# A change to a kernel

A Trainium2 kernel in raw Bass. Each change is traced through the code before it is run; then its result is given, and at the end why.

## The inputs

From the reference program:

~~~python
D_MODEL = 1024
BATCH = 1
SEQ = 256
DEPTH = 2
N_MIXERS = 2
N_SELF_HEADS = 12
N_MEM_HEADS = 4
HEAD_DIM = 64
SELF_WIDTH = N_SELF_HEADS * HEAD_DIM
MEM_WIDTH = N_MEM_HEADS * HEAD_DIM
MIX_WIDTH = SELF_WIDTH + MEM_WIDTH
N_MEM = 256
D_FF = -(-8 * D_MODEL // (3 * 256)) * 256
FOX_Q_BLOCK = 128
MOBA_BLOCK = 256
MOBA_TOPK = 3
MOBA_Q_CHUNK = 32
N_FOX_LAYERS = (DEPTH + 1) // 2
N_MOBA_LAYERS = DEPTH // 2
FOX_PROJ = 3 * SELF_WIDTH + N_SELF_HEADS + MEM_WIDTH
MOBA_PROJ = 3 * SELF_WIDTH + MEM_WIDTH
NEG = -1e30
RMS_EPS = 1e-6
DEPTH_2 = 1
CHUNK = 64
Q_BLOCK = 128
EPS = 1e-6
MLA_HEADS = 8
QK_NOPE = 64
QK_ROPE = 32
QK_HEAD = QK_NOPE + QK_ROPE
V_HEAD = 64
Q_LORA = 256
KV_LORA = 128
ROPE_THETA = 10000.0
LRU_WIDTH = 1024
LRU_BLOCKS = 8
LRU_BW = LRU_WIDTH // LRU_BLOCKS
CONV_WIDTH = 4
LRU_C = 8.0
PEER_HEADS = 8
N_KEYS = 128
N_EXPERTS = N_KEYS * N_KEYS
PEER_DKEY = 256
PEER_HALF = PEER_DKEY // 2
PEER_TOPK = 16
TOKEN_BLOCK = 128
_drawn_inputs = setup_inputs
def setup_inputs(seed=0):
    out = dict(first_inputs(seed))
    for name, value in second_inputs(seed + 1).items():
        if name != "x":
            out[name + "_2"] = value
    return out
def setup_inputs(seed=0):
    import zlib
    import numpy as np
    out = dict(_drawn_inputs(seed))
    spreads = {}
    factors = {'norm_mix': 3.374,
     'norm_mem': 8.0,
     'b_ada_2': 2.693,
     'norm1_g_2': 8.0,
     'q_a_norm_g_2': 8.0,
     'kv_a_norm_g_2': 8.0,
     'q_norm_g_2': 8.0,
     'k_norm_g_2': 8.0,
     'conv_b_2': 5.206,
     'b_rg_2': 30.474,
     'b_ig_2': 21.498,
     'norm2_g_2': 44.634}
    for name, (base, spread) in spreads.items():
        noise = np.random.default_rng([zlib.crc32(name.encode()), seed]).standard_normal(out[name].shape)
        drawn = base * np.exp(spread * noise) if base else spread * noise
        out[name] = __import__('jax').numpy.asarray(drawn.astype(out[name].dtype))
    for name, factor in factors.items():
        out[name] = (out[name] * factor).astype(out[name].dtype)
    return out
~~~

## The kernel

This version passes the check below. Parts that the changes do not touch are left out, as marked.

~~~python
from contextlib import ExitStack
import numpy as np
import concourse.bass as bass
from concourse import mybir
P = 128
T = 256
NB = T // P
D = 1024
KC = D // P
FF = 2816
NF = FF // P
HEADS = 12
ITEMS = 32
DH = 64
QKH = 96
NOPE, ROPE = 64, 32
MH = 8
LAG = 3
RING = 6
ADA_SLOTS = 3
ADA_FF0 = ADA_SLOTS * (NF - 4) // 2
SPLITS = 3
DMAU = 2
EXPK = 16
GROUPS = 16
ROWS = GROUPS * EXPK
JOIN_ROWS = 256
JOINS = 2 * 128 * 128 // JOIN_ROWS
UNDER_WAY = 3
SLOTS = 8
JOINT = (1, 4, 7)
V_LAG = 6
NO_ROW = float(1 << 20)
NKEYS = 128
NEG = -1e30
EPS = 1e-6
LRU_C = 8.0
F32 = mybir.dt.float32
F32R = mybir.dt.float32r
U32 = mybir.dt.uint32
I32 = mybir.dt.int32
ALU = mybir.AluOpType
ACT = mybir.ActivationFunctionType
# ... lines 44 to 62 left out
def stream_order():
    order = []
    for layer in range(2):
        at, gate = LAYER_AT[layer], 1 - layer
        first = {"q": at + 4 + gate, "k": at + 10 + gate, "v": at + 16 + gate, "qm": at + 22 + gate, "wo": at + 24 + gate}
        order += list(range(at, at + 4 + gate))
        order += [first[kind] + c for kind, c, _ in FUSED]
# ... lines 70 to 90 left out
    steps, at = [], 0
# ... lines 92 to 100 left out
LAT_AT = sum(LAYER_TILES) + 2 * PAIRS + 2 * (KC + 3 * NF)
# ... lines 102 to 113 left out
LX_TAKEN = sum(LAYER_TILES) + 3
# ... lines 115 to 135 left out
def two_blocks(nc, wstream, x_t, mem_t, cols, const, head_gains, c_rows, positions, w_krope, w_uq, w_ukv,
               w_rg, w_ig, sub_keys, w_ada, expert_u, expert_v, out):
    with ExitStack() as ctx:
# ... lines 139 to 143 left out
        def sem(name):
            return ctx.enter_context(nc.semaphore(name))
# ... lines 146 to 211 left out
        subk = sb("subk", [P, 16, NKEYS])
# ... lines 213 to 215 left out
        adat = sb("adat", [P, ADA_SLOTS])
# ... lines 217 to 235 left out
        hs8 = sb("hs8", [P, 4, 16])
        spl = sb("spl", [P, 5, 8])
        QQ = [(ada if j < 8 else latw)[:, (j % 8) * T:(j % 8 + 1) * T] for j in range(16)]
        S = mid[:, 0:4096]
        side = [attn[:, 2048 + a * D:2048 + (a + 1) * D] for a in range(2)]
        side += [late[:, 4096 + a * D:4096 + (a + 1) * D] for a in range(4)]
        side += [mid[:, 2048 + a * D:2048 + (a + 1) * D] for a in range(2)]
        side += [MEM[:, 4 * a:4 * a + 4, :].rearrange("p c t -> p (c t)") for a in range(2)]
        XNAT = ring[:, 0:2048].rearrange("p (b d) -> p b d", b=NB)
        G2 = ring[:, 2048:3072]
        DGATE = soft[:, 4 * T:8 * T]
        DIAG = wrg[:, :, :]
        expert_uv = nc.dram_tensor("expert_uv", (NKEYS * NKEYS, 2 * D), F32).ap()
        UV = [t[:, 2 * D * s:2 * D * (s + 1)]
              for t, s in ((attn, 0), (attn, 2), (attn, 3), (late, 0), (late, 1), (attn, 1), (late, 2), (late, 3))]
        tk = SQ[:, :, :].rearrange("p c t -> p (c t)")
        TK2, CAND, CAND2 = (tk[:, a * T:(a + 1) * T] for a in range(1, 4))
        small = tk[:, 1024:1536]
        EQ = soft[:, KC * 2 * (P + 1):KC * 2 * (P + 1) + 2 * T]
        PROD = tk[:, 1536:2048]
        pk_i = sb("pk_i", [P, 112], U32)
        idx = sb("idx", [P, 3, EXPK], U32)
        idx_v = sb("idx_v", [P, SLOTS], U32)
        no_row = sb("no_row", [P, SLOTS])
        dot = sb("dot", [P, 2, EXPK])
# ... lines 261 to 263 left out
        prob = sb("prob", [P, 2, EXPK])
        best2 = sb("best2", [P, 2, EXPK])
# ... lines 266 to 288 left out
        ada_landed = [sem(f"ada_landed{s}") for s in range(ADA_SLOTS)]
# ... lines 290 to 302 left out
        sums_set, pair_sums, root, mean_ready, diag_set, spread, rs_copied = (
            sem("sums_set"), sem("pair_sums"), sem("root"), sem("mean_ready"), sem("diag_set"), sem("spread"), sem("rs_copied"))
# ... lines 305 to 317 left out
        odd_squared = sem("odd_squared")
        lat_made, lat_scaled = sem("lat_made"), sem("lat_scaled")
        hsq_ready, hstd_ready, qk_normed = sem("hsq_ready"), sem("hstd_ready"), sem("qk_normed")
        lam_ready, sp_exp, sp_ln, sp_ready = sem("lam_ready"), sem("sp_exp"), sem("sp_ln"), sem("sp_ready")
        conv_ready, decay_ready, one_m_ready, root_ready, rec_ready = (
            sem("conv_ready"), sem("decay_ready"), sem("one_m_ready"), sem("root_ready"), sem("rec_ready"))
        y_ready, g2diag = sem("y_ready"), sem("g2diag")
        idx_ready, best_ready, gexp_ready, prob_ready, dot_ready, gelu_ready, w_ready = (
            sem("idx_ready"), sem("best_ready"), sem("gexp_ready"), sem("prob_ready"), sem("dot_ready"), sem("gelu_ready"),
            sem("w_ready"))
        topk_step = sem("topk_step")
        query_landed = [sem(f"query_landed{k}") for k in range(SIDE // 2)]
        rows_joined, joined_beside = [sem(f"rows_joined{k}") for k in range(UNDER_WAY)], sem("joined_beside")
        row_landed = [sem(f"row_landed{k}") for k in range(SLOTS)]
        v_landed = [row_landed[k] if k in JOINT else sem(f"v_landed{k}") for k in range(SLOTS)]
        tokens_marked, rows_picked = sem("tokens_marked"), sem("rows_picked")
        h2_ready = sem("h2_ready")
        diag_ready, row_used = sem("diag_ready"), sem("row_used")
        half_summed = sem("half_summed")
        result_ready, stored = sem("result_ready"), sem("stored")
        def counts():
            awaited, made = {}, {}
            def due(s, k=1):
                awaited[s.name] = awaited.get(s.name, 0) + k
                return awaited[s.name]
            def one(s, k=1):
                made[s.name] = made.get(s.name, 0) + k
# ... lines 345 to 374 left out
        def masks_by(layer, g):
            return mask_base[layer] + g + 1
        def low_heads(layer, pair):
            return HL[:, pair, :] if layer < 2 else MEMH[:, 4 + pair, :]
        def keys_of(pair, b):
            return T if pair >= 6 else P * (b + 1)
        def two(t, g, nk):
            return t[:, 2 * (g % 2):2 * (g % 2) + 2, 0:nk]
        def score_banks(nk):
            return PS[:, 4:6, 0:nk]
        def halves(bank, nk):
            return PS[:, bank, :].rearrange("p (s t) -> p s t", s=2)[:, :, 0:nk]
        def separate(rows):
            return rows // SLOTS * (SLOTS - len(JOINT)) + sum(k not in JOINT for k in range(rows % SLOTS))
        def joint(i):
            return i % SLOTS in JOINT
        def orders():
            weighed, spread = {}, {}
            for i in range(ROWS + SLOTS):
                r = i if joint(i) else i - SLOTS
                if 0 <= r < ROWS:
                    weighed[r] = len(weighed) + 1
                for r in (i, i + 1 - SLOTS):
                    if 0 <= r < ROWS and joint(r) == (r == i):
                        spread[r] = len(spread) + 1
            return weighed, spread
        weighed_by, spread_by = orders()
        first_weighed = [min(range(b * ROWS // 2, (b + 1) * ROWS // 2), key=weighed_by.get) for b in range(2)]
        last_weighed = [max(range(b * ROWS // 2, (b + 1) * ROWS // 2), key=weighed_by.get) for b in range(2)]
        block = ctx.enter_context(nc.Block())
        @block.sync
        def _(sp):
            order = stream_order()
            def unit_rows(a, i=None):
                if i is None:
                    return wstream[a // DMAU][:, (a % DMAU) * D:(a % DMAU + 1) * D]
                return wstream[bass.ds(i * (RING // DMAU) + a // DMAU, 1)].rearrange("o p e -> (o p) e")[
                    :, (a % DMAU) * D:(a % DMAU + 1) * D]
            def load(u, a, i=None):
                sp.dma_start(ring[:, (u % RING) * D:(u % RING + 1) * D], unit_rows(a, i)).then_inc(unit_landed[u % RING], 16)
            for layer in range(2):
# ... lines 416 to 448 left out
            sp.wait_ge(result_ready, 1)
            sp.dma_start(out[0], XNAT[:, 0, :]).then_inc(stored, 16)
            for g in range(2):
                sp.wait_ge(result_ready, g + 2)
                sp.dma_start(out[1][:, g * 512:(g + 1) * 512], XNAT[:, 1, g * 512:(g + 1) * 512]).then_inc(stored, 16)
            sp.wait_ge(stored, 16 * 3)
        @block.gpsimd
        def _(gp):
            gp.wait_ge(unit_landed[RING - 1], 16)
            for dst, src in ((cs, c_rows), (gains[:], head_gains), (pos_i[:], positions), (wkr[:], w_krope)):
                gp.dma_start(dst, src).then_inc(setup_loaded, 16)
            joined, paced = [0], [0]
            def join_rows(count):
                for c in range(joined[0], joined[0] + count):
                    table, half = ((expert_u, slice(0, D)), (expert_v, slice(D, 2 * D)))[c % 2]
                    rows = slice(c // 2 * JOIN_ROWS, (c // 2 + 1) * JOIN_ROWS)
                    k, nth = paced[0] % UNDER_WAY, paced[0] // UNDER_WAY
                    if nth:
                        gp.wait_ge(rows_joined[k], 16 * nth)
                    gp.dma_start(expert_uv[rows, half], table[rows, :]).then_inc(rows_joined[k], 16)
                    paced[0] += 1
                joined[0] += count
            def ada_and_rows(first, end):
                at = joined[0]
                with gp.Fori(first, end) as i:
                    for s in range(ADA_SLOTS):
                        gp.wait_ge(ada_used, i * ADA_SLOTS + (s + 1 - ADA_SLOTS))
                        gp.dma_start(ada_parts[s],
                                     w_ada[bass.ds(i * ADA_SLOTS + s, 1)].rearrange("o p e -> (o p) e")
                                     ).then_inc(ada_landed[s], 16)
                        if s < 2:
                            table, half = ((expert_u, slice(0, D)), (expert_v, slice(D, 2 * D)))[s]
                            rows = bass.ds(i * JOIN_ROWS + (at // 2 - first) * JOIN_ROWS, JOIN_ROWS)
                            gp.dma_start(expert_uv[rows, half], table[rows, :]).then_inc(joined_beside, 16)
                joined[0] += 2 * (end - first)
            for s in range(ADA_SLOTS):
                gp.dma_start(ada_parts[s], w_ada[s]).then_inc(ada_landed[s], 16)
            turns = 1 + ADA_FF0 // ADA_SLOTS
            join_rows(26)
            ada_and_rows(1, turns)
            join_rows(30)
            ada_and_rows(turns, 48 // ADA_SLOTS)
            join_rows(12)
            gp.wait_ge(down_done, 2 * NF)
            for dst, src in ((wuq, w_uq), (wukv, w_ukv), (wrg[:], w_rg), (wig[:], w_ig)):
                gp.dma_start(dst, src).then_inc(latent_loaded, 16)
            join_rows(30)
            assert joined[0] == JOINS
            gp.wait_ge(split_begun, WA_AT)
            gp.dma_start(subk[:], sub_keys).then_inc(keys_loaded, 16)
            freed_by_query = {5: 4, 6: 6, 7: 8}
            def row(i):
                n, k = i // EXPK, i % EXPK
                if i == 0:
                    gp.wait_ge(joined_beside, 16 * (JOINS - paced[0]))
                    for j in range(UNDER_WAY):
                        gp.wait_ge(rows_joined[j], 16 * (paced[0] // UNDER_WAY + (j < paced[0] % UNDER_WAY)))
                    gp.wait_ge(idx_ready, 1)
                elif i == EXPK // 2 or k == 0:
                    gp.wait_ge(idx_ready, n + 2)
                if i in freed_by_query:
                    gp.wait_ge(query_made, freed_by_query[i])
                s = i % SLOTS
                at = bass.IndirectOffsetOnAxis(ap=idx[:, n % 3, k:k + 1], axis=0)
                if s in JOINT:
                    if i >= SLOTS:
                        gp.wait_ge(row_used, weighed_by[i - SLOTS])
                    gp.indirect_dma_start(UV[s], None, expert_uv, at).then_inc(row_landed[s], 16)
                else:
                    if i >= SLOTS:
                        gp.wait_ge(dot_ready, i - SLOTS + 1)
                    gp.indirect_dma_start(UV[s][:, 0:D], None, expert_u, at).then_inc(row_landed[s], 16)
            def row_v(i):
                s = i % SLOTS
                if s in JOINT:
                    return
                gp.wait_ge(rows_picked, separate(i + 1))
                if i >= SLOTS:
                    gp.wait_ge(row_used, weighed_by[i - SLOTS])
                gp.indirect_dma_start(UV[s][:, D:2 * D], None, expert_v,
                                      bass.IndirectOffsetOnAxis(ap=idx_v[:, s:s + 1], axis=0),
                                      bounds_check=NKEYS * NKEYS - 1, oob_is_err=False).then_inc(v_landed[s], 16)
            for i in range(ROWS + V_LAG):
                if i < ROWS:
                    row(i)
                if i >= V_LAG:
                    row_v(i - V_LAG)
        @block.tensor
        def _(pe):
            due, one, own = counts()
            free = {}
# ... lines 540 to 580 left out
            def split_wide(bank, u, i, x, hi_waits=None, lo_waits=None):
                pe.wait_ge(hi_ready, u + 1 if i is None else i * RING + (u + 1))
                for k in range(KC):
# ... lines 584 to 586 left out
                    mm = pe.matmul(PS[:, bank, :].rearrange("p (s t) -> p s t", s=2), hi_of(u)[:, k * P:(k + 1) * P],
                                   x[:, :, k, :], start=(k == 0), stop=(k == KC - 1), skip_group_check=True)
# ... lines 589 to 591 left out
                for k in range(KC):
                    mm = pe.matmul(PS[:, bank, 0:T], lo_of(u)[:, k * P:(k + 1) * P], x[:, 0, k, :], start=False,
                                   stop=(k == KC - 1), skip_group_check=True)
# ... lines 595 to 599 left out
            def pair_half(bank, u, half, x):
                if half == 0:
# ... lines 602 to 605 left out
                for b in range(NB):
                    for q in range(4):
                        k = 4 * half + q
                        whi, wlo = (w[:, q * T:(q + 1) * T] for w in (hi_of(u), lo_of(u)))
                        for x, w in ((xh, whi), (xh, wlo), (xl, whi)):
                            first = b == 0 and q == 0 and w is whi and x is xh
                            mm = pe.matmul(PS[:, bank, b * T:(b + 1) * T], x[:, k, b * P:(b + 1) * P], w,
                                           start=first and half == 0, stop=(k == KC - 1 and x is xl), skip_group_check=True)
                            if first:
                                mm.then_inc(split_begun, 1)
                if half:
# ... lines 617 to 637 left out
            def group_scores(layer, g):
# ... lines 639 to 650 left out
                rows = [slice(DH * hh, DH * hh + DH) if layer < 2 else slice(0, QKH) for hh in range(2)]
                for hh, r in enumerate(rows):
# ... lines 653 to 657 left out
                for hh, r in enumerate(rows):
# ... lines 659 to 693 left out
            def out_part(bank, u, chunks, first=False, last=False, signal=False):
                pe.wait_ge(hi_ready, u + 1)
                for w, heads in ((hi_of(u), HH), (lo_of(u), HH), (hi_of(u), HL)):
                    if first is False:
                        pe.wait_ge(units_begun, u + 1)
                    for k in chunks:
                        mm = pe.matmul(PS[:, bank, 0:T], w[:, k * P:(k + 1) * P], heads[:, k, :],
                                       start=first, stop=last and heads is HL and k == chunks[-1], skip_group_check=True)
                        if signal:
                            mm.then_inc(split_begun, 1)
                        first = signal = False
                return mm
            pair_taken = {}
            def first_block(layer):
# ... lines 708 to 751 left out
                for c in range(HELD):
# ... lines 753 to 756 left out
                    out_part(bank["wo", c], u, PAIR_ORDER[:EARLY], first=True, signal=c == 0)
# ... lines 758 to 765 left out
                out_part(bank["wo", HELD], out_at + HELD, PAIR_ORDER[:EARLY], first=True)
                pe.wait_ge(heads_lo, base + 16)
                for c in range(HELD + 1):
                    mm = out_part(bank["wo", c], out_at + c, PAIR_ORDER[7 if c < HELD else EARLY:], last=True, signal=c > 0)
                    mm.then_inc(tile_for["res"], handed(bank["wo", c], "res"))
                for c in range(HELD + 1, KC):
                    u = out_at + c
                    begin(bank["wo", c])
                    mm = out_part(bank["wo", c], u, PAIR_ORDER, first=True, last=True, signal=True)
                    mm.then_inc(tile_for["res"], handed(bank["wo", c], "res"))
            def feed_forward(layer):
# ... lines 777 to 796 left out
                def down(f, par, u, i, first=False, last=False):
# ... lines 798 to 801 left out
                    for o in range(KC):
                        out_o = PS[:, 4 + o // 2, (o % 2) * T:(o % 2 + 1) * T]
                        whi, wlo = (w[:, o * P:(o + 1) * P] for w in (hi_of(u), lo_of(u)))
                        mm = pe.matmul(out_o, whi, FH[:, par, :], start=first and o % 2 == 0, stop=False,
                                       skip_group_check=True)
                        if o == 0:
                            mm.then_inc(split_begun, 1)
                        pe.matmul(out_o, wlo, FH[:, par, :], start=False, stop=False, skip_group_check=True)
                        mm = pe.matmul(out_o, whi, FL[:, par, :], start=False, stop=last, skip_group_check=True)
                        if last and o % 2 and o < KC - 1:
# ... lines 812 to 818 left out
                down(0, 0, u + 4, None, first=True)
# ... lines 820 to 829 left out
                down(NF - 1, (NF - 1) % 2, u, None, last=True)
# ... lines 831 to 848 left out
            def pair_part(c):
                s = odd_squared if c % 2 else squared
                pe.wait_ge(s, due(s))
                for b in range(NB):
                    mm = pe.matmul(PS[:, 3, 2 * b:2 * b + 2], SQ[:, c, b * P:(b + 1) * P], two_sums[:, c, :],
                                   start=c == 0 and b == 0, stop=c == KC - 1, skip_group_check=True)
                if c == KC - 1:
                    mm.then_inc(pair_sums, 1)
            def spread_row(a):
                pe.wait_ge(diag_set, a + 1)
                pe.matmul(PS[:, 4 + a, 0:T], ones[:, 0:P], DG[:, a * T:(a + 1) * T], start=True, stop=True).then_inc(spread, 1)
            def latent_coarse(c):
# ... lines 861 to 863 left out
                for k in range(KC):
                    if c == 0:
                        pe.wait_ge(xh_ready, due(xh_ready))
                    mm = pe.matmul(PS[:, at, 0:T + 2], hi_of(u)[:, k * P:(k + 1) * P], XGH[:, k, :], start=k == 0, stop=False,
                                   skip_group_check=True)
# ... lines 869 to 873 left out
                for k in range(KC):
                    pe.matmul(PS[:, at, 0:T + 2], lo_of(u)[:, k * P:(k + 1) * P], XGH[:, k, :], start=False, stop=k == KC - 1,
                              skip_group_check=True)
            def latent_fine(c):
                at, u = bank["lat", c], LAT_AT + c
                for k in range(KC):
                    if c == 0:
                        pe.wait_ge(xl_ready, due(xl_ready))
                    mm = pe.matmul(PS[:, at, 0:T], hi_of(u)[:, k * P:(k + 1) * P], XGL[:, k, :], start=False, stop=k == KC - 1,
                                   skip_group_check=True)
# ... lines 884 to 901 left out
            for c in range(KC):
# ... lines 903 to 906 left out
                for b in range(NB):
                    at = 2 * b * ROPE
                    pe.matmul(PS[:, ROPE_BANK, at:at + 2 * ROPE].rearrange("p (s e) -> p s e", s=2),
                              X2H[:, c, b * P:(b + 1) * P], WKR[:, :, c, :],
                              start=b == 0 and c == 0, stop=False, skip_group_check=True)
                    mm = pe.matmul(PS[:, ROPE_BANK, at:at + ROPE], X2L[:, c, b * P:(b + 1) * P], WKRH[:, c, :],
                                   start=False, stop=c == KC - 1, skip_group_check=True)
# ... lines 914 to 987 left out
            def key_scores(h, bank, blocks=range(NB)):
                begin(bank)
                for b in blocks:
                    for q in range(2):
                        j = 2 * h + q
                        mm = pe.matmul(PS[:, bank, b * T + q * NKEYS:b * T + (q + 1) * NKEYS],
# ... lines 994 to 1020 left out
                return made["act"]
            def scores_of(h):
                pe.wait_ge(took["act"], made["act"])
                key_scores(h, 6 + h % 2)
            def natural_h2(b):
                for g in range(2):
                    begin(4 + 2 * b + g)
                    for c in range(4):
                        mm = pe.transpose(PS[:, 4 + 2 * b + g, c * P:(c + 1) * P],
                                          XN[:, 4 * g + c, b * P:(b + 1) * P], ident)
                    mm.then_inc(h2_ready, 1)
            def weigh(i):
                r = i if joint(i) else i - SLOTS
                if not 0 <= r < ROWS:
                    return
                b = r // (ROWS // 2)
                pe.wait_ge(v_landed[r % SLOTS], 16 * (r // SLOTS + 1))
                pe.wait_ge(diag_ready, spread_by[r])
                for g in range(2):
                    if r == first_weighed[b]:
                        begin(2 * b + g)
                    mm = pe.matmul(PS[:, 2 * b + g, :], DIAG[:, r % 8, :], UV[r % SLOTS][:, D + g * 512:D + (g + 1) * 512],
                                   start=r == first_weighed[b], stop=r == last_weighed[b], skip_group_check=True)
                    if r == last_weighed[1] and g == 0:
                        mm.then_inc(half_summed, 1)
                mm.then_inc(row_used, 1)
            early_query(0, 0)
            chunk_sum(7)
            taken = early_query(1, 0)
            pe.wait_ge(keys_loaded, 16)
            pe.wait_ge(took["act"], taken)
            key_scores(0, 6, range(0, 1))
            early_query(0, 1)
            taken = early_query(1, 1)
            early_query(2, 0)
            early_query(3, 0)
# ... lines 1057 to 1060 left out
            pe.wait_ge(took["act"], taken + 2)
            key_scores(1, 7)
            early_query(4, 0)
            weigh(0)
            taken = early_query(5, 0)
            for i in range(1, EARLY_ROWS):
                weigh(i)
            pe.wait_ge(took["act"], taken)
            key_scores(2, 6)
            def weigh_rows(first, last):
                with pe.Fori(0, (last - first) // SLOTS) as turn:
                    for m in range(SLOTS):
                        r = first + m if joint(m) else first + m - SLOTS
                        pe.wait_ge(v_landed[m], turn * 16 + 16 * (r // SLOTS + 1))
                        pe.wait_ge(diag_ready, turn * SLOTS + spread_by[r])
                        for g in range(2):
                            mm = pe.matmul(PS[:, 2 * (first // (8 * EXPK)) + g, :], DIAG[:, m, :],
                                           UV[m][:, D + g * 512:D + (g + 1) * 512], start=False, stop=False, skip_group_check=True)
                        mm.then_inc(row_used, 1)
            for n in range(5):
                for k in range(EXPK):
                    if n or k >= EARLY_ROWS:
                        weigh(n * EXPK + k)
                    if k in QUERY_AT:
                        query(2 * (n + 3) + QUERY_AT.index(k))
                    if k == SCORES_AT:
                        scores_of(n + 3)
            weigh_rows(5 * EXPK, 6 * EXPK)
            natural_h2(1)
            weigh_rows(6 * EXPK, 8 * EXPK - SLOTS)
            for i in range(8 * EXPK - SLOTS, 8 * EXPK):
                weigh(i)
            for k in range(EXPK):
                weigh(8 * EXPK + k)
                if k in NATURAL_AT:
                    q = NATURAL_AT.index(k)
                    if q == 0:
                        pe.wait_ge(dot_ready, ROWS // 2)
# ... lines 1099 to 1106 left out
            weigh_rows(9 * EXPK, ROWS - SLOTS)
            for i in range(ROWS - SLOTS, ROWS + SLOTS):
                weigh(i)
        @block.scalar
        def _(act):
# ... lines 1112 to 1240 left out
            def feed_forward(layer):
# ... lines 1242 to 1281 left out
                for f in (NF - 2, NF - 1):
                    split_hi(u)
                    silu(f, f % 2)
                    if layer == 0:
                        half = KC // 2 * (f % 2)
                        chunks_hi(MEMH, MN, mem_normed, mh_ready, range(half, half + KC // 2))
# ... lines 1288 to 1322 left out
            act.wait_ge(spread, 1)
# ... lines 1324 to 1328 left out
            act.wait_ge(spread, 2)
# ... lines 1330 to 1429 left out
            def take_query(j):
                take(QQ[j], PS[:, 2 + j % 2, 0:T])
            def take_scores(h):
                take(S[:, h * 512:(h + 1) * 512], PS[:, 6 + h % 2, :])
            def exp_best(n):
                par = n % 2
                act.wait_ge(best_ready, n + 1)
                act.activation(gexp[:, par, 0:EXPK], best2[:, par, :], ACT.Exp, bias=gexp[:, par, 17:18],
                               accum_out=gexp[:, par, 16:17]).then_inc(gexp_ready, 1)
            def spread_weight(i):
                if i >= SLOTS:
                    act.wait_ge(row_used, weighed_by[i - SLOTS])
                act.wait_ge(w_ready, i + 1)
                act.activation(DIAG[:, i % 8, :], ident, ACT.Copy,
                               scale=wts[:, i % 8:i % 8 + 1]).then_inc(diag_ready, 1)
            def weight(i):
                n, k = i // EXPK, i % EXPK
                s = i % 8
                act.wait_ge(dot_ready, i + 1)
                act.activation(gel[:, s:s + 1], dot[:, n % 2, k:k + 1], ACT.Gelu_apprx_tanh).then_inc(gelu_ready, 1)
                if k == 0:
                    act.wait_ge(prob_ready, n + 1)
                act.wait_ge(gelu_ready, i + 1)
                act.activation(wts[:, s:s + 1], gel[:, s:s + 1], ACT.Copy, scale=prob[:, n % 2, k:k + 1]).then_inc(w_ready, 1)
                if joint(i):
                    spread_weight(i)
                if i + 1 >= SLOTS and not joint(i + 1):
                    spread_weight(i + 1 - SLOTS)
            def shift_query(j, cols, at):
                act.wait_ge(query_scaled, at)
                act.activation(QQ[j][:, cols], QQ[j][:, cols], ACT.Identity,
                               bias=query_shift[:, j:j + 1]).then_inc(took["act"], one(took["act"]))
            for j in range(2):
                shift_query(j, slice(0, P), j + 1)
            take(S[:, 0:T], PS[:, 6, 0:T])
            exp_best(0)
            for j in range(2):
                shift_query(j, slice(P, T), j + 3)
# ... lines 1468 to 1470 left out
            for j in range(2, 4):
                shift_query(j, slice(0, T), j + 3)
# ... lines 1473 to 1475 left out
            shift_query(4, slice(0, T), 7)
            for i in range(1, EARLY_ROWS):
                weight(i)
            shift_query(5, slice(0, T), 8)
            take_scores(2)
            for n in range(GROUPS):
                for k in range(EXPK):
                    if n or k >= EARLY_ROWS:
                        weight(n * EXPK + k)
# ... lines 1485 to 1487 left out
                        take_scores(n + 3)
                    if n == 8 and k - 1 in NATURAL_AT:
                        q = NATURAL_AT.index(k - 1)
                        take(XNAT[:, q // 2, (q % 2) * 512:(q % 2 + 1) * 512], PS[:, 4 + q % 2, :])
                    if n == 8 and k - 1 in GATE_AT:
                        g = GATE_AT.index(k - 1)
                        take(G2[:, g * 512:(g + 1) * 512], PS[:, 4 + g, :])
                    if n == 0 and k == 10:
                        exp_best(1)
                    if k == (11 if n else 15) and n + 2 < GROUPS:
                        exp_best(n + 2)
            for i in range(ROWS + 1 - SLOTS, ROWS):
                if not joint(i):
                    spread_weight(i)
        @block.vector
        def _(ve):
            due, one, own = counts()
            slopes = [2.0 ** (-8.0 * (h + 1) / HEADS) for h in range(HEADS)]
            def invert_rms(dst=RS):
                ve.wait_ge(took["std"], due(took["std"]))
                ve.reciprocal(dst[:], dst[:]).then_inc(vec_step, one(vec_step))
                ve.wait_ge(vec_step, own(vec_step))
            def add_square(c):
                ve.wait_ge(residual_squared, due(residual_squared))
                if c:
# ... lines 1513 to 1653 left out
            def ada_sum(landings, step, j, s):
# ... lines 1655 to 1659 left out
                ve.tensor_copy(mod[:, bass.ds(j, 1)], adat[:, s:s + 1]).then_inc(ada_used, 1)
# ... lines 1661 to 1669 left out
            def feed_forward(layer):
# ... lines 1671 to 1737 left out
                else:
                    with ve.Fori(0, (48 - ADA_FF0) // ADA_SLOTS) as i:
                        for m in range(2):
                            looped(u, i, m)
                            for a in ((0, 1) if m == 0 else (2,)):
                                ada_sum(i * 16 + 16 * (ADA_FF0 // ADA_SLOTS + 1), i * 3 + (steps + a + 1),
# ... lines 1744 to 1750 left out
                    with ve.Fori((48 - ADA_FF0) // ADA_SLOTS, loops) as i:
# ... lines 1752 to 1757 left out
                for f in (NF - 2, NF - 1):
# ... lines 1759 to 1765 left out
                    if layer == 0:
                        half = KC // 2 * (f % 2)
                        chunks_lo(MEML, MN, MEMH, mh_ready, ml_ready, range(half, half + KC // 2))
# ... lines 1769 to 1789 left out
            def trig(b, q):
# ... lines 1791 to 1804 left out
                turns = ang[:, 6 + b, q * 16:q * 16 + 16]
# ... lines 1806 to 1809 left out
                for part in (p1, p2, p3):
                    dst = ang[:, 2 + b, q * 16:q * 16 + 16]
                    ve.scalar_tensor_tensor(dst, turns, -part, src, ALU.mult, ALU.add).then_inc(vec_step, one(vec_step))
# ... lines 1813 to 1817 left out
                last = ve.tensor_scalar(dst, dst, float(np.nextafter(np.float32(np.pi), np.float32(0))),
                                        -float(np.nextafter(np.float32(np.pi), np.float32(0))), ALU.min, ALU.max)
                if b == NB - 1 and q:
                    last.then_inc(angle_ready, one(angle_ready))
                else:
                    last.then_inc(vec_step, one(vec_step))
# ... lines 1824 to 1978 left out
            for c in range(16):
# ... lines 1980 to 1996 left out
                if 1 <= c <= 4:
                    q = slice(2 * (c - 1), 2 * c)
# ... lines 1999 to 2003 left out
                if 4 <= c < 4 + 4:
                    q = slice(2 * (c - 4), 2 * (c - 4) + 2)
# ... lines 2006 to 2051 left out
            def scale_query(b):
                cols = slice(b * P, (b + 1) * P)
# ... lines 2054 to 2070 left out
            def top_part(n, q):
# ... lines 2072 to 2076 left out
                src = [S[:, at + p * NKEYS:at + (p + 1) * NKEYS] for p in range(2)]
                src2 = [TK2[:, p * NKEYS:(p + 1) * NKEYS] for p in range(2)]
# ... lines 2079 to 2117 left out
                else:
                    decode(n, q - 10, slice(0, EXPK))
            def decode(n, q, ks):
# ... lines 2121 to 2140 left out
                elif q == 4:
# ... lines 2142 to 2145 left out
                    ve.scalar_tensor_tensor(small[:, 128:144][:, ks], small[:, 96:112][:, ks], float(NKEYS),
# ... lines 2147 to 2149 left out
            def first_tops():
# ... lines 2151 to 2155 left out
                for q in range(6):
                    decode(0, q, slice(0, 8))
# ... lines 2158 to 2161 left out
            def probabilities(n):
# ... lines 2163 to 2165 left out
                if n >= 2:
                    ve.wait_ge(w_ready, EXPK * (n - 1))
                ve.wait_ge(topk_step, own(topk_step))
                ve.tensor_scalar(prob[:, par, :], gexp[:, par, 0:EXPK], gexp[:, par, 18:19], None,
                                 ALU.mult).then_inc(prob_ready, 1)
            def row_dot(i):
                n, k = i // EXPK, i % EXPK
                row = UV[i % SLOTS][:, 0:D]
                ve.wait_ge(row_landed[i % SLOTS], 16 * (i // SLOTS + 1))
                ve.tensor_tensor_reduce(row, row, H2N[n // 8], 1.0, 0.0, ALU.mult, ALU.add,
                                        dot[:, n % 2, k:k + 1]).then_inc(dot_ready, 1)
            def pick_row(i):
                n, k, s = i // EXPK, i % EXPK, i % SLOTS
                if s in JOINT:
                    return
                ve.wait_ge(w_ready, i + 1)
                ve.tensor_scalar(no_row[:, s:s + 1], wts[:, s:s + 1], 0.0, NO_ROW, ALU.is_equal,
                                 ALU.mult).then_inc(tokens_marked, 1)
                if i >= SLOTS:
                    ve.wait_ge(v_landed[s], 16 * (i // SLOTS))
                ve.wait_ge(tokens_marked, separate(i + 1))
                ve.tensor_tensor(idx_v[:, s:s + 1], no_row[:, s:s + 1], idx[:, n % 3, k:k + 1],
                                 ALU.add).then_inc(rows_picked, 1)
            def gated_sum(b, half=slice(0, 2)):
                cols = slice(half.start * 512, half.stop * 512)
                tmp = soft[:, 0:4 * T][:, cols]
                ve.tensor_tensor(tmp, PS[:, 2 * b + half.start:2 * b + half.stop, :].rearrange("p a e -> p (a e)"), G2[:, cols],
                                 ALU.mult).then_inc(vec_step, one(vec_step))
                ve.wait_ge(vec_step, own(vec_step))
                ve.tensor_tensor(XNAT[:, b, cols], XNAT[:, b, cols], tmp, ALU.add).then_inc(result_ready, 1)
            ve.wait_ge(took["act"], QUERIES_FROM + 3)
            first_tops()
            scale_query(1)
            for c in range(KC):
                scale_chunk(c)
            scale_queries(range(2, 4))
            for n in range(GROUPS):
                if n == 0:
                    probabilities(0)
                if n % 8 == 0:
# ... lines 2206 to 2213 stand in the diff
                    if n == 0 and k in (2, 4):
                        scale_queries(range(4 + k // 4, 5 + k // 4))
                    if n == 0 and 3 <= k < 9:
                        if k == 3:
                            ve.wait_ge(took["act"], SCORES_FROM + 3 * 2)
                        for q in range(3 * (k - 3), min(3 * (k - 2), EXPK)):
                            top_part(1, q)
                    elif n == 0 and k >= 9:
                        if k == 9:
                            ve.wait_ge(took["act"], SCORES_FROM + 3 * 3)
                        for q in range(3 * (k - 9), min(3 * (k - 8), EXPK)):
                            top_part(2, q)
                    elif n and n + 2 < GROUPS:
                        if n < 6 and k == 0:
                            ve.wait_ge(took["act"], SCORES_FROM + 3 * (n + 3))
                        top_part(n + 2, k)
                    if n == 1 and k < KC:
                        ve.tensor_scalar(DGATE[:, k * P:(k + 1) * P], ident, mod[:, 40 + k:41 + k], None,
# ... lines 2232 to 2237 stand in the diff
                        gated_sum(0)
            ve.wait_ge(half_summed, 1)
            gated_sum(1, slice(0, 1))
            ve.wait_ge(row_used, ROWS)
            gated_sum(1, slice(1, 2))
def _tiles(w):
    k, n = w.shape
    return w.reshape(k // P, P, n // P, P).transpose(2, 1, 0, 3).reshape(n // P, P, k)
def _pairs(w):
    n = w.shape[1] // T
    return w.reshape(2, 4, P, n, T).transpose(3, 0, 2, 1, 4).reshape(2 * n, P, D)
def _columns(v):
# ... lines 2250 to 2305 left out
def kernel(**inputs):
# ... lines 2307 to 2314 left out
    arrays = {
# ... lines 2316 to 2328 left out
        "sub_keys": n["sub_keys_2"][0].reshape(16, NKEYS, P).transpose(2, 0, 1),
        "w_ada": n["w_ada_2"][0].T.reshape(48, P, D),
        "expert_u": n["expert_u_2"][0],
        "expert_v": n["expert_v_2"][0],
# ... lines 2333 to 2335 left out
    args = [nc.dram_tensor(k, v.shape, mybir.dt.from_np(v.dtype), kind="ExternalInput").ap() for k, v in arrays.items()]
    args.append(nc.dram_tensor("out", (NB, P, D), F32, kind="ExternalOutput").ap())
# ... lines 2338 to 2340 left out
~~~

## The check

Each version is built for the chip and then run in the instruction-level simulator with its race detector on. The run must end, and the outputs must be finite and agree with the reference within bounds. A version can fail by a data race, a semaphore race, a deadlock, NaN or inf, wrong values, a read of memory that it has not written, or a refusal by the build. The simulator fills memory that was never written with NaN and refuses most reads of bytes that still belong to an earlier tile.

## Change 1, to the kernel above

~~~diff
--- before.py
+++ after.py
@@ -2206,8 +2206,6 @@
                     ve.wait_ge(h2_ready, 2 * (n // 8 + 1))
                 for k in range(EXPK):
                     row_dot(n * EXPK + k)
-                    if n or k:
-                        pick_row(n * EXPK + k - 1)
                     if n == 0 and k == 0:
                         for q in range(6):
                             decode(0, q, slice(8, EXPK))
@@ -2232,6 +2230,7 @@
                                          ALU.mult).then_inc(g2diag, one(g2diag))
                     if k == (4 if n else 14) and n + 1 < GROUPS:
                         probabilities(n + 1)
+                    pick_row(n * EXPK + k)
                     if n == 9 and k == 8:
                         ve.wait_ge(took["act"], FINAL_TAKEN)
                         ve.wait_ge(row_used, weighed_by[last_weighed[0]])
~~~

### Trace

1. Diff, in order.
 - Hunk 1 removes `if n or k: pick_row(n * EXPK + k - 1)`, which stood directly after `row_dot(n * EXPK + k)`.
 - Hunk 2 adds `pick_row(n * EXPK + k)` late in the same trip, after `probabilities(n + 1)` and before the `n == 9 and k == 8` block.
 - Touched: `no_row`, `idx_v`, `wts`, `idx[:, n % 3]`, and `w_ready`, `tokens_marked`, `v_landed`, `rows_picked`. Shapes are unchanged.

2. Is any pick lost or added? Before, i ran 0..254; now it runs 0..255. Row 255 has s = 7, which is in `JOINT = (1, 4, 7)`, so `pick_row(255)` returns. The counts agree: `separate(i + 1)` gives 1 for i = 0, 2 for i = 2, 5 for i = 6 and 6 for i = 8. These are exactly the increments made in order.

3. What moved relative to what? The old vector stream was row_dot(i), work of trip i, row_dot(i+1), pick(i). The new one is row_dot(i), work of trip i, pick(i), row_dot(i+1). Thus pick(i) crosses only row_dot(i+1), the `h2_ready` wait at group 8, and the gated-sum block at i = 152. The deadlock question is whether `ve.wait_ge(w_ready, i + 1)` or the `v_landed` wait can need dot_ready i+2.

4. First trips. pick(0) needs `weight(0)`, which needs dot_ready 1 and prob_ready 1. `probabilities(0)` precedes row_dot(0). Where `weight(0)` stands is left out, but the old pick(0) waited for it before `scale_queries` at k = 2, so it precedes `shift_query(4, ..., 7)`. The scalar waits before that need query_scaled of at most 6, reached before the group loop. Printed `weight(1)` and later come after `shift_query(4)`.

5. k = 1 returns (joint). At k = 2, row_dot(2) and `scale_queries(range(4, 5))` bring query_scaled to 7, then pick(2) waits w_ready 3. Scalar passes `shift_query(4)` and runs weights 1 and 2 with dot_ready 3 in hand. At k = 3, pick(3) needs w_ready 4.

6. Does `weight(3)` lie before `shift_query(5, ..., 8)`? `EARLY_ROWS` is not printed. In the passing order pick(3) preceded the k = 4 scaling, so `weight(3)` had to precede that shift, giving at least 4. `weight(4)` could also be early, needing dot_ready 5. At k = 4 row_dot(4) and the scaling come first and pick(4) returns, so neither value blocks. pick(5) follows query_scaled 8, letting scalar pass to later weights.

7. Scalar dependencies through PE. Before `weight(i)`, `spread_weight` needs at most row_used for joint row i-9, or for separate row i-16, weighed at PE step i-8. The latter needs `row_v(i-16)`, issued at pool step i-10, whose `row(i-10)` wants dot_ready of at most i-17. For i = 24, PE step 16 handles row 8, with its row_v at pool step 14 after `dot_ready, 7`. Nothing wants dot_ready 26.

8. Reuse of `idx_v`. pick(8) waits v_landed[0] >= 16. `row_v(0)` is issued after `row(6)`, which waits query_made 6 and the row 0..6 addresses. Old pick(6) also followed row 7's landing, but the new pick(6) needs less. For i = 152, `row_v(144)` follows `row(150)`, whose wait is `dot_ready, 143`. That closes.

9. `exp_best(n + 2)` stands after `weight` at k = 11 and waits best_ready n+3. pick(12) comes after top_part(n + 2, 12) in both versions, so whatever part signals it is equally early. For n = 0, exp_best(1) follows `weight(10)`; pick(11) follows trip 11's top parts as before. The k = 15 pick is joint.

10. Group borders. PE's `dot_ready, ROWS // 2` wants 128, reached by row_dot(127), and its step lies in group 8. At i = 152 the pick no longer waits for `FINAL_TAKEN`, an easier order. pick(127) is joint, so the moved `h2_ready` wait is harmless.

11. Data hazards. Scalar rewrites `wts[s]` for row i+8 only after dot_ready i+9, and pick(i) now stands eight row_dots earlier on the vector queue instead of seven. Reading `wts` is covered by `w_ready`; `no_row` to add by `tokens_marked`; `idx_v` against the old DMA by `v_landed`. Could `idx[:, n % 3]` be overwritten? Group n+2 decodes use slot (n+2) % 3, differing from n % 3, and group n+3 starts only after group n's picks.

12. Forecast: a pass, with lost overlap as the cost. The riskiest new position is the `w_ready` wait ahead of row_dot(i+1). It closes on `act.wait_ge(dot_ready, i + 1)`, which row_dot(i) already meets. The residue is the unprinted scalar lines.

Verdict before the run: it passes the check (chance of passing: 92 in 100).

### Result

The version passed the check. It also gave the right result on a Trainium2 chip.

## Why change 1 passed

A near version deadlocked:

~~~text
DeadlockException: Deadlock detected!
simulate(): machine quiescent with 29 timeline(s) still parked — deadlock:
  core 0 I-10614: parked on SemWait { wait: SyncWait { sync_type: semaphore, id: 173, ant_name: Some("query_scaled"), wait_mode: sem_ge_imm, wait_value: Some(7), wait_reg: None }, receive_overhead_ns: 8 }
  core 0 I-14595: parked on SemWait { wait: SyncWait { sync_type: semaphore, id: 214, ant_name: Some("w_ready"), wait_mode: sem_ge_imm, wait_value: Some(2), wait_reg: None }, receive_overhead_ns: 7 }
[cut]
~~~

From that version to this one (the hunks that bear on the fault; 13 others are left out):

~~~diff
--- before.py
+++ after.py
@@ -25,5 +25,9 @@
 GROUPS = 16
 ROWS = GROUPS * EXPK
+JOIN_ROWS = 256
+JOINS = 2 * 128 * 128 // JOIN_ROWS
+UNDER_WAY = 3
 SLOTS = 8
+JOINT = (1, 4, 7)
 V_LAG = 6
 NO_ROW = float(1 << 20)
@@ -2120,4 +2177,6 @@
             def pick_row(i):
                 n, k, s = i // EXPK, i % EXPK, i % SLOTS
+                if s in JOINT:
+                    return
                 ve.wait_ge(w_ready, i + 1)
                 ve.tensor_scalar(no_row[:, s:s + 1], wts[:, s:s + 1], 0.0, NO_ROW, ALU.is_equal,
@@ -2148,6 +2207,4 @@
                 for k in range(EXPK):
                     row_dot(n * EXPK + k)
-                    if n or k:
-                        pick_row(n * EXPK + k - 1)
                     if n == 0 and k == 0:
                         for q in range(6):
@@ -2174,7 +2231,8 @@
                     if k == (4 if n else 14) and n + 1 < GROUPS:
                         probabilities(n + 1)
+                    pick_row(n * EXPK + k)
                     if n == 9 and k == 8:
                         ve.wait_ge(took["act"], FINAL_TAKEN)
-                        ve.wait_ge(row_used, ROWS // 2)
+                        ve.wait_ge(row_used, weighed_by[last_weighed[0]])
                         gated_sum(0)
             ve.wait_ge(half_summed, 1)
~~~

The easiest break is at the start of group 0. The scalar engine runs `shift_query(4, slice(0, T), 7)` before `weight(1)`. The vector engine supplies that seventh `query_scaled` only in trip k = 2, by `scale_queries(range(4 + k // 4, 5 + k // 4))`. A pick of row 1 before that call therefore waits for ever.

The near version did this: in trip k = 2 its `pick_row(n * EXPK + k - 1)` stood ahead of the scaling and waited `w_ready` for i + 1 = 2. The message shows both halves, `query_scaled` at 7 and `w_ready` at 2. It names no engines; likely they are scalar and vector.

Here `if s in JOINT: return` with `JOINT = (1, 4, 7)` drops the pick of row 1. The first pick after row 0 is row 2, now placed after the scaling of trip 2, with three dots counted. The late position alone would not help: a pick of row 1 at the end of trip 1 would still precede the scaling (not run). The kernel before the change had the same return, and its pick of row 2 came in trip 3. The rule comes from the code's waits and the message.

The trace in hindsight. The forecast of a pass was right; the lost overlap that step 12 adds is not measured here. Step 5 decided it: "k = 1 returns (joint)", and the scaling of trip 2 precedes the pick of row 2. Recounted: `separate` gives 1, 2, 5 and 6; `row(14)` waits for 7; `row(150)` waits for 143; n = 9, k = 8 is row 152.

The line that step 12 names, `act.wait_ge(dot_ready, i + 1)`, is true but insufficient. A pick of row 1 would have its two dots and still hang behind `query_scaled` 7, so the return from step 5 must be added.

Step 4 inferred the place of `weight(0)`, and step 6 that of `weight(3)`, from the passing order. Step 9 rests on the unprinted signal of `best_ready`. The simulator pass and the correct chip run settle these doubts.

To carry over. When a wait on another engine's result moves within an in-order instruction stream, walk the first trips and check that every increment the other engine needs before producing that result is issued ahead of the wait. Note which iterations skip the wait, since one skipped trip may be all that breaks the cycle.
